# A change to a kernel

A Trainium2 kernel in raw Bass. Each change is traced through the code before it is run; then its result is given, and at the end why.

## The inputs

From the reference program:

~~~python
D_MODEL = 1024
BATCH = 1
SEQ = 2048
DEPTH = 1
CTX_LEN = 256
GRID_W = 64
EPS = 1e-6
D_RNN = 512
RNN_BLOCKS = 8
RNN_BLOCK_W = D_RNN // RNN_BLOCKS
RNN_CONV_W = 4
RNN_CONV_LEFT = 2
LRU_C = 8.0
HEAD_DIM = 64
N_Q_HEADS = 8
N_KV_HEADS = 2
Q_PER_KV = N_Q_HEADS // N_KV_HEADS
D_ATTN = N_Q_HEADS * HEAD_DIM
D_KV = N_KV_HEADS * HEAD_DIM
D_MIX = D_RNN + D_ATTN
D_IN = 2 * D_RNN + D_ATTN + 2 * D_KV
IN_SPLITS = (D_RNN, 2 * D_RNN, 2 * D_RNN + D_ATTN, 2 * D_RNN + D_ATTN + D_KV)
WINDOW = 128
BLOCK_Q = 128
ROPE_THETA = 10000.0
NEG_INF = -1e30
D_FF = 2816
FFN_CONV_W = 3
FFN_CONV_LEFT = 1
kernel_name = "hybrid_rglru_swa_convffn_dit_layer"
_drawn_inputs = setup_inputs
def setup_inputs(seed: int = 0) -> dict:
    key = jax.random.key(seed)
    ks = jax.random.split(key, 25)
    nrm = jax.random.normal
    f32 = jnp.float32
    a0 = jax.random.uniform(ks[14], (DEPTH, 2, D_RNN), f32, 0.9, 0.999)
    return {
        "x": nrm(ks[0], (BATCH, SEQ, D_MODEL), f32),
        "c": nrm(ks[1], (BATCH, D_MODEL), f32),
        "ctx": nrm(ks[2], (BATCH, CTX_LEN, D_MODEL), f32),
        "c_ctx": nrm(ks[3], (D_MODEL,), f32),
        "w_mod": nrm(ks[4], (DEPTH, D_MODEL, 6 * D_MODEL), f32) * (0.5 * D_MODEL ** -0.5),
        "b_mod": nrm(ks[5], (DEPTH, 6 * D_MODEL), f32) * 0.02,
        "norm1_g": 1.0 + 0.02 * nrm(ks[6], (DEPTH, D_MODEL), f32),
        "w_in": nrm(ks[7], (DEPTH, D_MODEL, D_IN), f32) * D_MODEL ** -0.5,
        "rnn_conv_w": nrm(ks[8], (DEPTH, RNN_CONV_W, D_RNN), f32) * RNN_CONV_W ** -0.5,
        "rnn_conv_b": nrm(ks[9], (DEPTH, D_RNN), f32) * 0.02,
        "lru_w_a": nrm(ks[10], (DEPTH, 2, RNN_BLOCKS, RNN_BLOCK_W, RNN_BLOCK_W), f32) * RNN_BLOCK_W ** -0.5,
        "lru_b_a": nrm(ks[11], (DEPTH, 2, D_RNN), f32) * 0.02,
        "lru_w_i": nrm(ks[12], (DEPTH, 2, RNN_BLOCKS, RNN_BLOCK_W, RNN_BLOCK_W), f32) * RNN_BLOCK_W ** -0.5,
        "lru_b_i": nrm(ks[13], (DEPTH, 2, D_RNN), f32) * 0.02,
        "lru_lam": jnp.log(a0) - jnp.log1p(-a0),
        "attn_sink": nrm(ks[15], (DEPTH, N_Q_HEADS), f32) * 0.5,
        "gn_rnn": 1.0 + 0.02 * nrm(ks[16], (DEPTH, D_RNN), f32),
        "gn_attn": 1.0 + 0.02 * nrm(ks[17], (DEPTH, D_ATTN), f32),
        "w_out": nrm(ks[18], (DEPTH, D_MIX, D_MODEL), f32) * D_MIX ** -0.5,
        "norm2_g": 1.0 + 0.02 * nrm(ks[19], (DEPTH, D_MODEL), f32),
        "w_up": nrm(ks[20], (DEPTH, D_MODEL, 2 * D_FF), f32) * D_MODEL ** -0.5,
        "ffn_conv_w": nrm(ks[21], (DEPTH, FFN_CONV_W, 2 * D_FF), f32) * FFN_CONV_W ** -0.5,
        "ffn_conv_b": nrm(ks[22], (DEPTH, 2 * D_FF), f32) * 0.02,
        "w_down": nrm(ks[23], (DEPTH, D_FF, D_MODEL), f32) * D_FF ** -0.5,
        "final_g": 1.0 + 0.02 * nrm(ks[24], (D_MODEL,), f32),
    }
def setup_inputs(seed=0):
    import zlib
    import numpy as np
    out = dict(_drawn_inputs(seed))
    spreads = {}
    factors = {'norm1_g': 8.0,
     'rnn_conv_b': 4.119,
     'lru_b_a': 27.051,
     'lru_b_i': 24.215,
     'attn_sink': 8.0,
     'gn_rnn': 23.481,
     'gn_attn': 25.645,
     'norm2_g': 8.0,
     'ffn_conv_b': 8.0,
     'final_g': 8.141}
    for name, (base, spread) in spreads.items():
        noise = np.random.default_rng([zlib.crc32(name.encode()), seed]).standard_normal(out[name].shape)
        drawn = base * np.exp(spread * noise) if base else spread * noise
        out[name] = __import__('jax').numpy.asarray(drawn.astype(out[name].dtype))
    for name, factor in factors.items():
        out[name] = (out[name] * factor).astype(out[name].dtype)
    return out
~~~

## The kernel

This version passes the check below. Parts that the changes do not touch are left out, as marked.

~~~python
from contextlib import ExitStack
import numpy as np
import concourse.bass as bass
from concourse import mybir
from concourse.alu_op_type import AluOpType as ALU
F32 = mybir.dt.float32
F32R = mybir.dt.float32r
BF16 = mybir.dt.bfloat16
ACT = mybir.ActivationFunctionType
AX_X = mybir.AxisListType.X
ds = bass.ds
P = 128
D = 1024
KD = D // P
S = 2048
L = 256
# ... lines 17 to 20 left out
RNN_TILES = D_RNN // P
D_ATTN = 512
HEAD = 64
N_HEADS = 8
N_KV = 2
PER_KV = N_HEADS // N_KV
SCALE = HEAD ** -0.5
# ... lines 28 to 31 left out
FT = D_FF // P
BQ = 128
NB = S // BQ
CH = 512
# ... lines 36 to 39 left out
class Kit:
    def __init__(self, nc, ctx):
        self.nc, self.ctx = nc, ctx
        self.psum = ctx.enter_context(nc.psum_tensor("psum", [P, 8, CH], F32))
        self.phase_sems = []
    def sem(self, name):
        self.phase_sems.append(self.nc.alloc_semaphore(name))
        return self.phase_sems[-1]
# ... lines 48 to 57 left out
def modulation_and_norm(k, a, hT_hi, hT_lo, keep, scratch):
    nc, psum = k.nc, k.psum
    ident, aff2 = keep["ident"], keep["aff2"]
    w_mod, b_mod, mod_rows = a["w_mod"], a["b_mod"], scratch["mod"]
    with ExitStack() as ctx:
        def sb(name, shape, dt=F32):
            return ctx.enter_context(nc.sbuf_tensor(name, shape, dt))
# ... lines 65 to 97 left out
        ROW_BANK, SMALL_BANK, TP_BANK = (0, 1), 2, (3, 4, 5, 6)
        PAIRS = T // (2 * P)
        CHUNKS = 6 * D // CH
        with nc.Block() as block:
# ... lines 102 to 112 left out
            def _(pool):
# ... lines 114 to 117 left out
                def bias(q, slot):
# ... lines 119 to 142 left out
            def _(act):
# ... lines 144 to 148 left out
                def pair(n, z, following):
# ... lines 150 to 156 left out
                    for kt in range(KD):
                        act.wait_ge(s_tp, n * KD + kt + 1)
                        act.wait_ge(s_lo, n * KD + kt + 1)
                        act.activation(t32[kt % 2][:], psum[:, TP_BANK[kt % 4], 0:2 * P], ACT.Identity,
                                       bias=aff1[:, z, 1, kt:kt + 1], scale=aff1[:, z, 0, kt:kt + 1]).then_inc(s_t32, 1)
# ... lines 162 to 171 left out
            def _(pe):
# ... lines 173 to 176 left out
                def chunk(q, slot, turn):
                    pe.wait_ge(s_row_out, q + 1)
                    pe.wait_ge(s_w[slot], turn * 16 + 16)
                    for kt in range(KD):
                        mm = pe.matmul(psum[0:2, ROW_BANK[slot], :], cond_silu[:, :, kt], w_slot[slot][:, kt, :], start=(kt == 0), stop=(kt == KD - 1))
# ... lines 182 to 186 left out
                def pair(n):
                    pe.wait_ge(s_xn, n * 2 + 2)
                    for kt in range(KD):
                        pe.wait_ge(s_t32, n * KD + kt + 1)
                        for j in range(2):
                            tp = pe.transpose(psum[:, TP_BANK[kt % 4], j * P:(j + 1) * P], x_slot[j][:, kt * P:(kt + 1) * P], ident[:])
# ... lines 193 to 204 left out
            def _(dve):
# ... lines 206 to 222 left out
                for z in range(2):
                    at = z * 2 * KD
# ... lines 225 to 247 left out
def input_projection(k, a, hT_hi, hT_lo, scratch):
    nc, psum = k.nc, k.psum
    w_in = a["w_in"]
    with ExitStack() as ctx:
        def sb(name, shape, dt=F32):
            return ctx.enter_context(nc.sbuf_tensor(name, shape, dt))
# ... lines 254 to 290 left out
        def chunks(with_ctx):
            return [(c, c * CH, CH) for c in range(NCH)] + ([(NCH, S, L)] if with_ctx else [])
        def bank(slot, c):
            return 4 * slot + c if c < NCH else 4 * (1 - slot) + 3
        with nc.Block() as block:
            @block.sync
            def _(sp):
                def load(m, slot, turn):
                    sp.wait_ge(s_lo, m + 1)
                    sp.dma_start(w_raw[slot][:], w_in[0, :, ds(m * P, P)].rearrange("(k p) n -> p k n", p=P)).then_inc(s_w[slot], 16)
                def body(sp, m, slot, turn, unit, with_ctx, rope, dram, row, nctx, nrope, last):
                    if not last:
                        load(m + 1, 1 - slot, None)
                    for c, t0, n in chunks(with_ctx):
                        if rope:
# ... lines 306 to 308 left out
                            dst = (ds(row * P, P), slice(t0, t0 + n))
                            sp.dma_start(scratch["qk_hi"][dst[0], dst[1]], cut_hi[half][:, 0:n].bitcast(F32)).then_inc(s_cut_stored[half], 16)
                            sp.dma_start(scratch["qk_lo"][dst[0], dst[1]], cut_lo[half][:, 0:n].bitcast(F32)).then_inc(s_cut_stored[half], 16)
                        else:
                            sp.wait_ge(s_stage, unit + c + 5)
                            sp.dma_start(dram[ds(row * P, P), t0:t0 + n], stage[c][:, 0:n]).then_inc(s_free[c], 16)
# ... lines 315 to 324 left out
            def _(pool):
                pool.sem_inc(s_lo, 2)
                def cut(m, slot):
                    pool.wait_ge(s_hi, m + 1)
                    nc.gpsimd.tensor_tensor(w_lo[slot][:], w_raw[slot][:], w_hi[slot][:].bitcast(F32), ALU.subtract).then_inc(s_lo, 1)
                def body(pool, m, slot, turn, unit, with_ctx, rope, dram, row, nctx, nrope, last):
# ... lines 331 to 335 left out
            def _(act):
# ... lines 337 to 342 left out
                def cut(slot, turn, units_before):
                    act.wait_ge(s_w[slot], turn * 16 + 16)
                    act.wait_ge(s_acc, units_before + 1)
                    act.activation(w_hi[slot][:], w_raw[slot][:], ACT.Copy).then_inc(s_hi, 1)
                def body(act, m, slot, turn, unit, with_ctx, rope, dram, row, nctx, nrope, last):
                    if not last:
                        cut(1 - slot, turn + slot, unit)
                    for c, t0, n in chunks(with_ctx):
                        act.wait_ge(s_acc, unit + c + 2)
                        act.wait_ge(s_free[c], ((m if c < NCH else nctx) + 1) * 16)
                        act.activation(stage[c][:, 0:n], psum[:, bank(slot, c), 0:n], ACT.Copy).then_inc(s_stage, 1)
# ... lines 354 to 356 left out
            def _(pe):
                def body(pe, m, slot, turn, unit, with_ctx, rope, dram, row, nctx, nrope, last):
                    pe.wait_ge(s_lo, m + 3)
                    for c, t0, n in chunks(with_ctx):
                        pe.wait_ge(s_stage, unit + c + 1)
                        for kt in range(KD):
                            for wp, hp in ((w_hi, hT_hi), (w_hi, hT_lo), (w_lo, hT_hi)):
                                mm = pe.matmul(psum[:, bank(slot, c), 0:n], wp[slot][:, kt, :], hp[:, kt, t0:t0 + n],
                                               start=(kt == 0 and wp is w_hi and hp is hT_hi), stop=(kt == KD - 1 and wp is w_lo))
                        mm.then_inc(s_acc, 1)
                walk(body)(pe)
            @block.vector
            def _(dve):
                dve.wait_ge(s_rope, 32)
                def rotated(dve, m, slot, turn, unit, with_ctx, rope, dram, row, nctx, nrope, last):
# ... lines 372 to 374 left out
                    for c, t0, n in chunks(with_ctx):
# ... lines 376 to 378 left out
                        if c < NCH:
                            nc.vector.tensor_tensor(turned[:], stage[c][:], cos[:, t0:t0 + n], ALU.mult).then_inc(s_step, 1)
                            nc.vector.stream_shuffle(swapped[:], stage[c][:], [(i + 16) % 32 for i in range(32)]).then_inc(s_step, 1)
                            dve.wait_ge(s_step, done + 2)
                            nc.vector.tensor_tensor(swapped[:], swapped[:], sin[:, t0:t0 + n], ALU.mult).then_inc(s_step, 1)
# ... lines 384 to 389 left out
                        nc.vector.tensor_tensor(cut_lo[half][:, 0:n], stage[c][:, 0:n], cut_hi[half][:, 0:n].bitcast(F32), ALU.subtract).then_inc(s_cut, 1)
                walk(rotated)(dve)
def mixers(k, a, keep, scratch):
    nc, psum = k.nc, k.psum
    ident = keep["ident"]
    GAP = 4
    LAT = L + GAP
    W = LAT + S
    KW = L + P + S + P
    SUB = 4
    HEADS = SUB * N_HEADS
# ... lines 401 to 419 stand in the diff
    with ExitStack() as ctx:
        def sb(name, shape, dt=F32):
            return ctx.enter_context(nc.sbuf_tensor(name, shape, dt))
        keys = sb("keys_hi_lo", [P, N_KV, KW], F32R)
# ... lines 424 to 431 stand in the diff
        oT = sb("oT", [P, CH])
        o_scaled = sb("o_scaled", [P, PER_KV, 2 * HEAD])
        o_tok = sb("o_tok", [P, D_ATTN])
        o_out = sb("o_out", [P, 4, P])
        ident_bf = sb("ident_bf", [P, P], BF16)
        mask_before, mask_after = sb("mask_before", [P, P], BF16), sb("mask_after", [P, P], BF16)
        mask_first, mask_last = sb("mask_first", [P, ROUNDS, P], BF16), sb("mask_last", [P, ROUNDS, P], BF16)
        sink = sb("sink", [P, N_HEADS])
        neg_sink = sb("neg_sink", [P, N_HEADS])
        row_max, neg_max, row_sum, sink_in, sink_exp, inv_sum = (
            [sb(f"{n}{i}", [P, N_HEADS]) for i in range(2)] for n in ("row_max", "neg_max", "row_sum", "sink_in", "sink_exp", "inv_sum"))
        gate_raw = sb("gate_raw", [P, 4, P])
        gate_hi, gate_lo = sb("gate_hi", [P, 4, P], F32R), sb("gate_lo", [P, 4, P], F32R)
        g_r = [sb("decay_gate0", [P, W + GAP]), sb("decay_gate1", [P, W + GAP])]
        g_i = [sb(f"input_gate{d}", [P, W]) for d in range(2)]
        th = [sb(f"tanh_half{d}", [P, W]) for d in range(2)]
        x_pad = g_r[1]
# ... lines 449 to 454 left out
        sem = k.sem
# ... lines 456 to 458 left out
        s_q = [sem(f"q_landed{i}") for i in range(2)]
        s_vraw = [sem(f"v_landed{i}") for i in range(2)]
        s_vt = sem("v_transposed")
        s_vhi = sem("v_hi_ready")
        s_misc = sem("shared_bank_taken")
# ... lines 464 to 470 stand in the diff
        s_tok, s_ssq, s_msq = sem("o_tok_ready"), sem("o_sumsq_ready"), sem("o_mean_square_ready")
        s_gbias, s_gelu_turn = sem("gate_biases_ready"), sem("gelu_square_seen")
        o_ssq, gate_bias = sb("o_ssq", [P, 1]), sb("gate_bias", [P, 4])
        s_ostored = sem("o_stored")
        s_gw, s_gwhi, s_gwlo = sem("gate_w_landed"), sem("gate_hi_ready"), sem("gate_lo_ready")
        s_gacc, s_gout = sem("gate_in_psum"), sem("gate_out")
        s_xr, s_xg = sem("xr_landed"), sem("xg_landed")
        s_pre, s_sg, s_gelu = sem("gelu_arg_ready"), sem("gelu_sigmoid_ready"), sem("gelu_ready")
        s_xi = sem("gated_x_ready")
        s_th, s_a, s_sq = sem("tanh_ready"), sem("decay_ready"), sem("sqrt_ready")
        s_v, s_hi, s_lo = sem("rnn_vector_step"), sem("xc_hi_ready"), sem("xc_lo_ready")
        s_y, s_ystored = sem("y_ready"), sem("y_stored")
# ... lines 483 to 492 stand in the diff
            with eng.Fori(0, ROUNDS - 1) as it:
                body(it, False)
            body(ROUNDS - 1, True)
        with nc.Block() as block:
            @block.sync
            def _(sp):
                rows = (("rnn_conv_w", 16), ("rnn_conv_b", 4), ("lru_b_a", 8), ("lru_b_i", 8), ("lru_lam", 8))
                at = 0
                for name, n in rows:
                    src = a[name][0] if name != "rnn_conv_b" else a[name]
                    sp.dma_start(par_rows[at:at + n, :], src.rearrange("a (j p) -> (a j) p", p=P)).then_inc(s_par, 16)
                    at += n
                def load_q(n, par_):
# ... lines 506 to 508 left out
                    for tile, top, low in ((q_same, hi, lo), (q_cross, lo, hi)):
# ... lines 510 to 518 left out
                def body(it, last):
                    for n in range(SUB):
                        sp.wait_ge(s_vt, it * SUB + n + 2)
                        load_v(ds(it * (SUB * P) + (n + 1) * P, P), (n + 1) % 2)
                        if not (last and n == SUB - 1):
                            sp.wait_ge(s_sc, it * HEADS + n * N_HEADS + 1)
                            load_q(it * SUB + n + 1, (n + 1) % 2)
                        if n:
                            store(it, n - 1)
                        if n == SUB - 1:
                            sp.wait_ge(s_y, it + 1)
                            sp.dma_start(scratch["mix"][ds(it * P, P), :], g_i[0][:, LAT:W]).then_inc(s_ystored, 16)
                    store(it, SUB - 1)
                def store(it, n):
                    sp.wait_ge(s_misc, event(it, "out", n) + 2)
                    sp.dma_start(scratch["mix"][D_RNN:D, ds(it * (SUB * P) + n * P, P)].rearrange("(f p) t -> p f t", p=P),
# ... lines 535 to 539 left out
            def _(pool):
# ... lines 541 to 547 left out
                def load_xr(it):
                    pool.dma_start(x_pad[:, 2:2 + L], scratch["xr"][ds(it * P, P), S:T]).then_inc(s_xr, 16)
# ... lines 550 to 557 left out
                nc.gpsimd.tensor_copy(ident_bf[:], ident[:]).then_inc(s_mask, 1)
# ... lines 559 to 573 left out
                def body(it, last):
# ... lines 575 to 581 left out
                    pool.wait_ge(s_gout, it * GATE_UNITS + GATE_UNITS + 4)
                    for d in range(2):
                        nc.gpsimd.tensor_tensor(g_i[d][:], g_i[d][:], xc[:], ALU.mult).then_inc(s_xi, 1)
# ... lines 585 to 595 left out
            def _(act):
                for kv in range(N_KV):
                    rows = slice(D_ATTN + kv * HEAD, D_ATTN + (kv + 1) * HEAD)
                    for half, src in ((0, scratch["qk_hi"]), (1, scratch["qk_lo"])):
                        dst = keys[half * HEAD:(half + 1) * HEAD, kv, :].bitcast(F32)
                        act.dma_start(dst[:, 0:L], src[rows, S:T]).then_inc(s_keys, 16)
                        act.dma_start(dst[:, L + P:L + P + S], src[rows, 0:S]).then_inc(s_keys, 16)
                act.dma_start(sink[:], a["attn_sink"].broadcast_to([P, N_HEADS])).then_inc(s_sink, 16)
# ... lines 604 to 606 left out
                act.activation(sp_e[:], sp_e[:], ACT.Exp, scale=-1.0).then_inc(s_parc, 1)
                act.sem_inc(s_gout, 4)
                act.sem_inc(s_exp, 2)
# ... lines 610 to 612 left out
                def body(it, last):
                    act.wait_ge(s_ystored, it * 16 + 16)
                    act.wait_ge(s_gap, it + 4)
                    act.wait_ge(s_gbias, it + 1)
                    for g in range(2):
                        for d in range(2):
                            bias = gate_bias[:, g * 2 + d:g * 2 + d + 1]
# ... lines 620 to 653 stand in the diff
                        if u in (1, 2):
                            d = u - 1
                            act.activation(th[d][:], g_r[d][:, 0:W], ACT.Tanh, scale=c_tanh[:, ds(it + d * RNN_TILES, 1)]).then_inc(s_th, 1)
                        if u in (3, 4):
                            d = u - 3
                            act.wait_ge(s_th, it * 2 + d + 1)
                            act.activation(g_r[d][:, 0:W], g_r[d][:, 0:W], ACT.Exp, scale=c_exp[:, ds(it + d * RNN_TILES, 1)]).then_inc(s_a, 1)
# ... lines 661 to 666 left out
            def _(pe):
                pe.wait_ge(s_par, 80)
                pe.transpose(psum[:, 7, 0:44], par_rows[:], ident[0:44, 0:44]).then_inc(s_parT, 1)
                def turn_v(e, slot, landed):
                    pe.wait_ge(s_vraw[slot], landed)
                    pe.wait_ge(s_misc, e + 1)
                    pe.transpose(psum[:, MISC, 0:P], v_raw[slot][:], ident[:]).then_inc(s_vt, 1)
# ... lines 674 to 679 left out
                def body(it, last):
                    pe.wait_ge(s_gwlo, it + 1)
                    pe.wait_ge(s_lo, it + 1)
                    pe.wait_ge(s_exp, it * HEADS + 2)
                    for g in range(2):
                        for d in range(2):
                            for c, t0, n in rnn_chunks():
# ... lines 687 to 696 stand in the diff
                            if h == 0:
                                pe.wait_ge(s_q[slot], (it * 2 + n // 2) * 64 + 64)
                            pe.wait_ge(s_exp, it * HEADS + u + 1)
# ... lines 700 to 741 stand in the diff
                                tp = pe.transpose(psum[:, MISC, f * P:(f + 1) * P], o_tok[:, f * P:(f + 1) * P], ident[:])
                            tp.then_inc(s_out, 1)
# ... lines 744 to 751 stand in the diff
                dve.sem_inc(s_ssq, 1)
                dve.sem_inc(s_msq, 1)
                for kv in range(N_KV):
                    for at in (L, L + P + S):
                        dve.memset(keys[:, kv, at:at + P].bitcast(F32), 0.0).then_inc(s_pads, 1)
                dve.memset(v_ring[:, 3, :, :].bitcast(F32), 0.0).then_inc(s_pads, 1)
                for t in (g_r[0], g_i[0], g_i[1]):
                    dve.memset(t[:, L:LAT], 0.5).then_inc(s_gap, 1)
# ... lines 760 to 762 left out
                dve.tensor_scalar(neg_sink[:], sink[:], -1.0, None, ALU.mult).then_inc(s_mx, 1)
# ... lines 764 to 785 left out
                def cut_v(slot_ap, count):
                    dve.wait_ge(s_vt, count + 1)
                    src = psum[:, MISC, 0:P].rearrange("p (g d) -> p g d", g=N_KV)
                    dve.tensor_copy(slot_ap[:, :, 0:HEAD], src).then_inc(s_vhi, 1)
                    dve.wait_ge(s_vhi, count + 1)
                    dve.tensor_tensor(slot_ap[:, :, HEAD:2 * HEAD], src, slot_ap[:, :, 0:HEAD].bitcast(F32), ALU.subtract).then_inc(s_misc, 1)
# ... lines 792 to 794 left out
                def convolve(it, done):
                    for at, n in ((0, 2), (2 + L, GAP), (2 + W, 1)):
                        dve.memset(x_pad[:, at:at + n], 0.0).then_inc(s_pad0, 1)
# ... lines 798 to 804 left out
                    dve.memset(x_pad[:, L:LAT], 0.5).then_inc(s_gap, 1)
# ... lines 806 to 808 left out
                def cut_x(it):
                    dve.tensor_copy(xc_hi[:], xc[:]).then_inc(s_hi, 1)
                    dve.wait_ge(s_hi, it + 1)
                    dve.tensor_tensor(xc_lo[:], xc[:], xc_hi[:].bitcast(F32), ALU.subtract).then_inc(s_lo, 1)
                def cut_gates(it):
                    dve.wait_ge(s_gw, it * 64 + 64)
                    dve.tensor_copy(gate_hi[:], gate_raw[:]).then_inc(s_gwhi, 1)
                    dve.wait_ge(s_gwhi, it + 1)
                    dve.tensor_tensor(gate_lo[:], gate_raw[:], gate_hi[:].bitcast(F32), ALU.subtract).then_inc(s_gwlo, 1)
                convolve(0, 0)
                cut_x(0)
                cut_gates(0)
# ... lines 821 to 844 stand in the diff
                            G = u // 4 - 1
                            n, kv = (G // 2) % 2, G % 2
                            cols = slice(kv * 4, kv * 4 + 4)
                            dve.wait_ge(s_ses, it * GROUPS + G + 1)
# ... lines 849 to 856 stand in the diff
                            dve.wait_ge(s_ssq, it * SUB + G // 2 + 1)
                            dve.tensor_tensor(o_scaled[:], psum[:, MISC, :].rearrange("p (h d) -> p h d", h=PER_KV),
                                              inv_sum[n][:, kv * 4:kv * 4 + 4].rearrange("p (h o) -> p h o", o=1).broadcast_to([P, PER_KV, 2 * HEAD]), ALU.mult).then_inc(s_misc, 1)
                            dve.wait_ge(s_misc, event(it, "turn", G) + 2)
                            dve.wait_ge(s_out, it * SUB + G // 2 + 1)
                            dve.tensor_tensor(o_tok[:, kv * 256:(kv + 1) * 256].rearrange("p (h d) -> p h d", h=PER_KV),
                                              o_scaled[:, :, 0:HEAD], o_scaled[:, :, HEAD:2 * HEAD], ALU.add).then_inc(s_tok, 1)
                            if kv == 1:
                                dve.wait_ge(s_tok, it * GROUPS + G + 1)
                                dve.wait_ge(s_msq, it * SUB + G // 2 + 1)
                                dve.tensor_tensor_reduce(o_scaled[:].rearrange("p h d -> p (h d)"), o_tok[:], o_tok[:], 1.0, 0.0, ALU.mult, ALU.add,
                                                         o_ssq[:]).then_inc(s_ssq, 1)
                                dve.wait_ge(s_ssq, it * SUB + G // 2 + 2)
                                dve.tensor_scalar(keep["msq_attn"][:, ds(it * SUB + G // 2, 1)], o_ssq[:], 1.0 / D_ATTN, EPS, ALU.mult, ALU.add).then_inc(s_msq, 1)
                        if u in (8, 11):
# ... lines 872 to 874 left out
                            dve.scalar_tensor_tensor(th[d][:], g_r[d][:, 0:W], 1.0, th[d][:], ALU.add, ALU.mult).then_inc(s_v, 1)
                        if u in (9, 12):
# ... lines 877 to 879 left out
                            dve.tensor_tensor(th[d][:], th[d][:], g_i[d][:], ALU.mult).then_inc(s_v, 1)
                        if u in (10, 13):
# ... lines 882 to 884 left out
                            def seq(t, t0, n):
                                return t[:, t0:t0 + n] if step == 1 else t[:, t0:t0 + n][:, ::-1]
                            end = g_i[d][:, L - 1:L] if d == 0 else g_i[d][:, 0:1]
                            dve.tensor_tensor_scan(seq(g_i[d], 0, L), seq(g_r[d], 0, L), seq(th[d], 0, L), 0.0, ALU.mult, ALU.add).then_inc(s_v, 1)
                            dve.wait_ge(s_v, base + 3 + 4 * d)
                            dve.tensor_tensor_scan(seq(g_i[d], LAT, S), seq(g_r[d], LAT, S), seq(th[d], LAT, S), end, ALU.mult, ALU.add).then_inc(s_v, 1)
                        if u == 14:
                            dve.wait_ge(s_v, base + 8)
                            dve.tensor_tensor(g_i[0][:, LAT:W], g_i[0][:, LAT:W], g_i[1][:, LAT:W], ALU.add).then_inc(s_v, 1)
                        if u == 15:
                            dve.wait_ge(s_v, base + 9)
                            dve.wait_ge(s_gelu, it + 1)
                            dve.tensor_tensor(g_i[0][:, LAT:W], g_i[0][:, LAT:W], gel[:], ALU.mult).then_inc(s_y, 1)
# ... lines 898 to 906 left out
def output_projection(k, a, x1, rstd2, keep, scratch):
    nc, psum = k.nc, k.psum
    with ExitStack() as ctx:
        def sb(name, shape, dt=F32):
            return ctx.enter_context(nc.sbuf_tensor(name, shape, dt))
# ... lines 912 to 919 left out
        part = [sb(f"rnn_part{i}", [P, CH]) for i in range(2)]
# ... lines 921 to 951 left out
        with nc.Block() as block:
# ... lines 953 to 1050 left out
            def _(pe):
                pe.wait_ge(s_gain, 32)
                pe.transpose(psum[:, SS_BANK, 0:KD], gain_rows[:], keep["ident"][0:KD, 0:KD]).then_inc(s_gainT, 1)
                def tile(n, s, first):
# ... lines 1055 to 1060 left out
                    for half in range(2):
                        pe.wait_ge(s_mid, n * 2 + half + 1)
                        for group in range(2):
                            for kt in range(group * RNN_TILES, (group + 1) * RNN_TILES):
                                if first and half == 0:
                                    pe.wait_ge(s_wlo, kt + 3)
                                at, end = kt == group * RNN_TILES, kt == (group + 1) * RNN_TILES - 1
# ... lines 1068 to 1070 left out
                                mm = pe.matmul(psum[:, 2 * half + group, :], mix_lo[s][:, kt, :], w_hi[:, kt, cols], start=False, stop=end)
# ... lines 1072 to 1113 left out
def modulate_x1(k, x1, rstd2, h2T_hi, h2T_lo, keep):
    nc, psum = k.nc, k.psum
    ident, aff2 = keep["ident"], keep["aff2"]
    QUADS = NB // 4
    with ExitStack() as ctx:
        xn = [ctx.enter_context(nc.sbuf_tensor(f"x1_norm{i}", [P, 4, 2 * P], F32)) for i in range(2)]
# ... lines 1120 to 1125 left out
        with nc.Block() as block:
# ... lines 1127 to 1134 left out
            def _(pe):
                with pe.Fori(0, QUADS) as q:
                    for kt in range(KD):
                        pe.wait_ge(s_xn, q * (KD // 2) + kt // 2 + 1)
                        pe.wait_ge(s_t32, q * KD + kt + 1)
                        for j in range(4):
                            tp = pe.transpose(psum[:, kt, j * P:(j + 1) * P], xn[kt // 2 % 2][:, j, (kt % 2) * P:(kt % 2 + 1) * P], ident[:])
# ... lines 1142 to 1161 left out
def up_projection(k, a, h2T_hi, h2T_lo, keep, scratch):
    nc, psum = k.nc, k.psum
    with ExitStack() as ctx:
        def sb(name, shape, dt=F32):
            return ctx.enter_context(nc.sbuf_tensor(name, shape, dt))
# ... lines 1167 to 1188 left out
        with nc.Block() as block:
# ... lines 1190 to 1256 left out
            def _(pe):
                pe.wait_ge(s_par, 64)
                for i in range(2):
                    tp = pe.transpose(psum[:, 7, i * 4 * FT:(i + 1) * 4 * FT], par_rows[i][:], keep["ident"][0:4 * FT, 0:4 * FT])
                tp.then_inc(s_parT, 1)
                pe.wait_ge(s_parc, 1)
                with pe.Fori(0, FT) as j:
                    for g in range(2):
                        pe.wait_ge(s_wlo, j * 2 + g + 3)
                        for c in range(NCH):
                            pe.wait_ge(s_evac, j * 8 + g * 4 + c + 1)
                            bank, cols = psum[:, 4 * g + c, :], slice(c * CH, (c + 1) * CH)
                            for kt in range(KD):
                                pe.matmul(bank, w_hi[g][:, kt, :], h2T_hi[:, kt, cols], start=(kt == 0), stop=False)
                                pe.matmul(bank, w_hi[g][:, kt, :], h2T_lo[:, kt, cols], start=False, stop=False)
                                mm = pe.matmul(bank, w_lo[g][:, kt, :], h2T_hi[:, kt, cols], start=False, stop=(kt == KD - 1))
# ... lines 1273 to 1301 left out
def down_projection(k, a, out, scratch):
    nc, psum = k.nc, k.psum
    with ExitStack() as ctx:
        def sb(name, shape, dt=F32):
            return ctx.enter_context(nc.sbuf_tensor(name, shape, dt))
# ... lines 1307 to 1336 left out
        with nc.Block() as block:
# ... lines 1338 to 1423 left out
            def _(pe):
                def tile(u, s, bank, first):
                    pe.wait_ge(s_gated, u + 1)
                    pe.wait_ge(s_lo, u + 3)
                    for kt in range(FT):
# ... lines 1429 to 1432 left out
                        mm = pe.matmul(psum[:, bank, :], a_lo[s][:, kt, :], w_hi[:, kt, :], start=False, stop=(kt == FT - 1))
# ... lines 1434 to 1492 left out
def build(nc, a, out):
    ctx = ExitStack()
    with ctx:
# ... lines 1496 to 1515 left out
        h2T_hi, h2T_lo = (h2T_life.enter_context(nc.sbuf_tensor(n, [P, KD, S], F32R)) for n in ("h2T_hi", "h2T_lo"))
# ... lines 1517 to 1548 left out
~~~

## The check

Each version is built for the chip and then run in the instruction-level simulator with its race detector on. The run must end, and the outputs must be finite and agree with the reference within bounds. A version can fail by a data race, a semaphore race, a deadlock, NaN or inf, wrong values, a read of memory that it has not written, or a refusal by the build. The simulator fills memory that was never written with NaN and refuses most reads of bytes that still belong to an earlier tile.

## Change 1, to the kernel above

~~~diff
--- before.py
+++ after.py
@@ -401,19 +401,17 @@
     GROUPS = SUB * N_KV
     ROUNDS = NB // SUB
     GATE_UNITS = 4 * (NCH + 1)
+    PACKETS = 5 * GROUPS
+    PV_AT, TURN_AT, SCALE_AT, OUT_AT, V_AT = 7, 8, 9, 14, 2
+    STEPS = HEADS + 7
     DVE_RNN = 13
     assert ROUNDS == RNN_TILES
     EVENTS = []
-    for u in range(HEADS + 5):
-        n8 = u % 8
-        if n8 == 1 and u < HEADS:
-            EVENTS.append(("v", u // 8))
-        if u >= 6 and (u - 6) % 4 == 0 and (u - 6) // 4 < GROUPS:
-            EVENTS.append(("pv", (u - 6) // 4))
-        if u >= 7 and (u - 7) % 4 == 0 and (u - 7) // 4 < GROUPS:
-            EVENTS.append(("turn", (u - 7) // 4))
-        if u >= 12 and (u - 12) % 8 == 0 and (u - 12) // 8 < SUB:
-            EVENTS.append(("out", (u - 12) // 8))
+    for u in range(STEPS):
+        for kind, first, every, count in (("v", V_AT, N_HEADS, SUB), ("pv", PV_AT, PER_KV, GROUPS),
+                                          ("turn", TURN_AT, PER_KV, GROUPS), ("out", OUT_AT, N_HEADS, SUB)):
+            if (u - first) % every == 0 and 0 <= (u - first) // every < count:
+                EVENTS.append((kind, (u - first) // every))
     PRE = 3
     def event(it, kind, index):
         return it * len(EVENTS) + EVENTS.index((kind, index)) + PRE
@@ -424,8 +422,8 @@
         q_same = [sb(f"q_hi_lo{i}", [P, N_HEADS, P], F32R) for i in range(2)]
         q_cross = [sb(f"q_lo_hi{i}", [P, N_HEADS, P], F32R) for i in range(2)]
         prob = [sb(f"prob{i}", [P, 5 * P]) for i in range(2)]
-        pT_hi = [sb(f"probT_hi{i}", [P, 5, PER_KV, P], F32R) for i in range(2)]
-        pT_lo = [sb(f"probT_lo{i}", [P, 5, PER_KV, P], F32R) for i in range(2)]
+        pT_hi = [sb(f"probT_hi{i}", [P, PER_KV, 5, P], F32R) for i in range(2)]
+        pT_lo = [sb(f"probT_lo{i}", [P, PER_KV, 5, P], F32R) for i in range(2)]
         v_raw = [sb(f"v_raw{i}", [P, P]) for i in range(2)]
         v_ctx = sb("v_ctx", [P, 2, N_KV, 2 * HEAD], F32R)
         v_ring = sb("v_ring", [P, 4, N_KV, 2 * HEAD], F32R)
@@ -464,7 +462,7 @@
         s_sc = sem("scores_ready")
         s_mx, s_nm = sem("row_max_ready"), sem("neg_max_ready")
         s_exp = sem("prob_ready")
-        s_pt = sem("prob_transposed")
+        s_pt, s_pttail = sem("prob_packet_transposed"), sem("prob_tail_transposed")
         s_pthi, s_ptlo = sem("probT_hi_ready"), sem("probT_lo_ready")
         s_pv, s_turn, s_out = sem("pv_ready"), sem("oT_turned"), sem("o_turned")
         s_sin, s_ses, s_den, s_inv = sem("sink_in_ready"), sem("sink_exp_ready"), sem("sum_ready"), sem("inv_sum_ready")
@@ -483,10 +481,12 @@
         s_pad0 = sem("x_pad_zeroed")
         s_gap = sem("gaps_filled")
         s_series = sem("series_step")
-        GATE_BANKS, S_BANK, PT_BANK, MISC = 4, (0, 2), 4, 6
-        PT = psum[:, PT_BANK:PT_BANK + 2, :].rearrange("p b c -> p (b c)")[:, 0:5 * P]
-        def S_cols(s, c0, c1):
-            return psum[:, S_BANK[s]:S_BANK[s] + 2, :].rearrange("p b c -> p (b c)")[:, c0:c1]
+        GATE_BANKS, PT_BANKS, MISC = (0, 1, 2, 3), (4, 5, 7), 6
+        S_SLOT = [psum[:, 2 * i:2 * i + 2, :].rearrange("p b c -> p (b c)")[:, P:6 * P] for i in range(2)]
+        def packets_of(w):
+            return [w // 4 * 5 + p for p in ((0,), (1,), (2,), (3, 4))[w % 4]]
+        def packet_of(tile, Q):
+            return tile[Q // 5 % 2][:].rearrange("p h b q -> p (h b q)")[:, (Q % 5) * CH:(Q % 5 + 1) * CH]
         def rnn_chunks():
             return [(0, 0, L)] + [(1 + c, LAT + c * CH, CH) for c in range(NCH)]
         def rounds(eng, body):
@@ -620,34 +620,37 @@
                             for c, t0, n in rnn_chunks():
                                 v = (g * 2 + d) * (NCH + 1) + c
                                 act.wait_ge(s_gacc, it * GATE_UNITS + v + 1)
-                                act.activation((g_r, g_i)[g][d][:, t0:t0 + n], psum[:, v % GATE_BANKS, 0:n], ACT.Sigmoid, bias=bias).then_inc(s_gout, 1)
+                                act.activation((g_r, g_i)[g][d][:, t0:t0 + n], psum[:, GATE_BANKS[v % 4], 0:n], ACT.Sigmoid, bias=bias).then_inc(s_gout, 1)
                     act.wait_ge(s_pre, it * 3 + 3)
                     act.activation(gel[:], gel[:], ACT.Sigmoid, scale=GELU_C).then_inc(s_sg, 1)
-                    for u in range(HEADS + 5):
-                        if u < HEADS:
-                            s, h, n = u % 2, u % 8, (u // 8) % 2
-                            act.wait_ge(s_nm, it * HEADS + u + 1)
-                            act.wait_ge(s_pt, it * HEADS + u + 1)
-                            act.activation(prob[s][:], S_cols(s, P, 6 * P), ACT.Exp, bias=neg_max[n][:, h:h + 1], scale=SCALE,
-                                           accum_out=row_sum[n][:, h:h + 1]).then_inc(s_exp, 1)
+                    for u in range(STEPS):
+                        if 3 <= u < HEADS + 3:
+                            for Q in packets_of(u - 3):
+                                act.wait_ge(s_pt, it * PACKETS + Q + 1)
+                                act.wait_ge(s_pv, it * GROUPS + Q // 5 + 1)
+                                act.activation(packet_of(pT_hi, Q), psum[:, PT_BANKS[Q % 3], :], ACT.Copy).then_inc(s_pthi, 1)
                         if 1 <= u <= HEADS:
                             w = u - 1
-                            G = w // 4
-                            act.wait_ge(s_pt, it * HEADS + w + 3)
-                            act.wait_ge(s_pv, it * GROUPS + G + 1)
-                            act.activation(pT_hi[G % 2][:, :, w % 4, :], PT.rearrange("p (b q) -> p b q", q=P), ACT.Copy).then_inc(s_pthi, 1)
+                            s, h, n = w % 2, w % 8, (w // 8) % 2
+                            act.wait_ge(s_nm, it * HEADS + w + 1)
+                            if w % 4 == 1 and w > 4:
+                                act.wait_ge(s_pt, it * PACKETS + w // 4 * 5)
+                            elif w >= 2:
+                                act.wait_ge(s_pttail, it * 3 * GROUPS + (w - 2) // 4 * 3 + (w - 2) % 4 + 1)
+                            act.activation(prob[s][:], S_SLOT[s], ACT.Exp, bias=neg_max[n][:, h:h + 1], scale=SCALE,
+                                           accum_out=row_sum[n][:, h:h + 1]).then_inc(s_exp, 1)
                         if u % 4 == 0 and 4 <= u <= HEADS:
                             G = u // 4 - 1
                             n, kv = (G // 2) % 2, G % 2
                             act.wait_ge(s_sin, it * GROUPS + G + 1)
                             act.activation(sink_exp[n][:, kv * 4:kv * 4 + 4], sink_in[n][:, kv * 4:kv * 4 + 4], ACT.Exp).then_inc(s_ses, 1)
-                        if u >= 6 and (u - 6) % 4 == 0 and (u - 6) // 4 < GROUPS:
-                            G = (u - 6) // 4
+                        if u >= PV_AT and (u - PV_AT) % 4 == 0 and (u - PV_AT) // 4 < GROUPS:
+                            G = (u - PV_AT) // 4
                             act.wait_ge(s_pv, it * GROUPS + G + 3)
                             act.wait_ge(s_turn, it * GROUPS + G + 1)
                             act.activation(oT[:], psum[:, MISC, :], ACT.Copy).then_inc(s_misc, 1)
-                        if u >= 12 and (u - 12) % 8 == 0 and (u - 12) // 8 < SUB:
-                            n = (u - 12) // 8
+                        if u >= OUT_AT and (u - OUT_AT) % 8 == 0:
+                            n = (u - OUT_AT) // 8
                             act.wait_ge(s_out, it * SUB + n + 2)
                             act.wait_ge(s_ostored, (it * SUB + n) * 16 + 16)
                             act.activation(o_out[:].rearrange("p f t -> p (f t)"), psum[:, MISC, :], ACT.Copy).then_inc(s_misc, 1)
@@ -687,10 +690,10 @@
                                 v = (g * 2 + d) * (NCH + 1) + c
                                 pe.wait_ge(s_gout, it * GATE_UNITS + v + 1)
                                 for i, (wt, xt) in enumerate(((gate_hi, xc_hi), (gate_hi, xc_lo), (gate_lo, xc_hi))):
-                                    mm = pe.matmul(psum[:, v % GATE_BANKS, 0:n], wt[:, g * 2 + d, :], xt[:, t0:t0 + n], start=(i == 0), stop=(i == 2))
+                                    mm = pe.matmul(psum[:, GATE_BANKS[v % 4], 0:n], wt[:, g * 2 + d, :], xt[:, t0:t0 + n], start=(i == 0), stop=(i == 2))
                                 mm.then_inc(s_gacc, 1)
                     pe.wait_ge(s_gout, it * GATE_UNITS + GATE_UNITS + 4)
-                    for u in range(HEADS + 5):
+                    for u in range(STEPS):
                         if u < HEADS:
                             s, h, n = u % 2, u % 8, u // 8
                             kv, slot = h // PER_KV, n % 2
@@ -700,42 +703,49 @@
                             local = ds(it * (SUB * P) + n * P + L, 3 * P)
                             before = mask_first[:, ds(it, 1), :].rearrange("p o c -> p (o c)") if n == 0 else mask_before[:]
                             after = mask_last[:, ds(it, 1), :].rearrange("p o c -> p (o c)") if n == SUB - 1 else mask_after[:]
-                            pe.matmul(S_cols(s, P, 4 * P), q_same[slot][:, h, :], keys[:, kv, local], start=True, stop=False)
-                            pe.matmul(S_cols(s, P, 4 * P), q_cross[slot][:, h, :], keys[:, kv, local], start=False, stop=False)
-                            pe.matmul(S_cols(s, P, 2 * P), ident_bf[:], before, start=False, stop=False)
-                            pe.matmul(S_cols(s, 3 * P, 4 * P), ident_bf[:], after, start=False, stop=True)
-                            pe.matmul(S_cols(s, 4 * P, 6 * P), q_same[slot][:, h, :], keys[:, kv, 0:L], start=True, stop=False)
-                            pe.matmul(S_cols(s, 4 * P, 6 * P), q_cross[slot][:, h, :], keys[:, kv, 0:L], start=False, stop=True).then_inc(s_sc, 1)
-                        if 1 <= u <= HEADS:
-                            w = u - 1
+                            band, context = S_SLOT[s][:, 0:3 * P], S_SLOT[s][:, 3 * P:5 * P]
+                            pe.matmul(band, q_same[slot][:, h, :], keys[:, kv, local], start=True, stop=False)
+                            pe.matmul(band, q_cross[slot][:, h, :], keys[:, kv, local], start=False, stop=False)
+                            pe.matmul(band[:, 0:P], ident_bf[:], before, start=False, stop=False)
+                            pe.matmul(band[:, 2 * P:3 * P], ident_bf[:], after, start=False, stop=True)
+                            pe.matmul(context, q_same[slot][:, h, :], keys[:, kv, 0:L], start=True, stop=False)
+                            pe.matmul(context, q_cross[slot][:, h, :], keys[:, kv, 0:L], start=False, stop=True).then_inc(s_sc, 1)
+                        if 2 <= u < HEADS + 2:
+                            w = u - 2
                             pe.wait_ge(s_exp, it * HEADS + w + 3)
-                            pe.wait_ge(s_ptlo, it * HEADS + w + 1)
                             for b in range(5):
-                                tp = pe.transpose(PT[:, b * P:(b + 1) * P], prob[w % 2][:, b * P:(b + 1) * P], ident[:])
-                            tp.then_inc(s_pt, 1)
-                        if u % 8 == 1 and u < HEADS:
+                                i = w % 4 * 5 + b
+                                Q = w // 4 * 5 + i // 4
+                                if i % 4 == 0:
+                                    pe.wait_ge(s_ptlo, it * PACKETS + Q + 1)
+                                tp = pe.transpose(psum[:, PT_BANKS[Q % 3], i % 4 * P:(i % 4 + 1) * P], prob[w % 2][:, b * P:(b + 1) * P], ident[:])
+                                if i % 4 == 3:
+                                    tp.then_inc(s_pt, 1)
+                                elif b == 4:
+                                    tp.then_inc(s_pttail, 1)
+                        if u % 8 == V_AT and u < HEADS:
                             n = u // 8
                             slot = (n + 1) % 2
                             turn_v(event(it, "v", n), slot, (it * 2 + n // 2) * 16 + (32 if slot == 1 else 48))
-                        if u >= 6 and (u - 6) % 4 == 0 and (u - 6) // 4 < GROUPS:
-                            G = (u - 6) // 4
+                        if u >= PV_AT and (u - PV_AT) % 4 == 0 and (u - PV_AT) // 4 < GROUPS:
+                            G = (u - PV_AT) // 4
                             n, kv = G // 2, G % 2
-                            pe.wait_ge(s_ptlo, it * HEADS + 4 * G + 5)
+                            pe.wait_ge(s_ptlo, it * PACKETS + 5 * G + 8)
                             e = event(it, "pv", G)
                             pe.wait_ge(s_misc, e + 1)
                             for b in range(5):
                                 v_b = v_ring[:, (n - 1 + b) % 4, kv, :] if b < 3 else v_ctx[:, b - 3, kv, :]
                                 for pT in (pT_hi, pT_lo):
-                                    mm = pe.matmul(psum[:, MISC, :], v_b, pT[G % 2][:, b, :, :], start=(b == 0 and pT is pT_hi), stop=(b == 4 and pT is pT_lo))
+                                    mm = pe.matmul(psum[:, MISC, :], v_b, pT[G % 2][:, :, b, :], start=(b == 0 and pT is pT_hi), stop=(b == 4 and pT is pT_lo))
                             mm.then_inc(s_pv, 1)
-                        if u >= 7 and (u - 7) % 4 == 0 and (u - 7) // 4 < GROUPS:
-                            G = (u - 7) // 4
+                        if u >= TURN_AT and (u - TURN_AT) % 4 == 0 and (u - TURN_AT) // 4 < GROUPS:
+                            G = (u - TURN_AT) // 4
                             pe.wait_ge(s_misc, event(it, "turn", G) + 1)
                             for h in range(PER_KV):
                                 tp = pe.transpose(psum[:, MISC, h * P:(h + 1) * P], oT[:, h * P:(h + 1) * P], ident[:])
                             tp.then_inc(s_turn, 1)
-                        if u >= 12 and (u - 12) % 8 == 0 and (u - 12) // 8 < SUB:
-                            n = (u - 12) // 8
+                        if u >= OUT_AT and (u - OUT_AT) % 8 == 0:
+                            n = (u - OUT_AT) // 8
                             pe.wait_ge(s_tok, it * GROUPS + 2 * n + 2)
                             pe.wait_ge(s_misc, event(it, "out", n) + 1)
                             for f in range(4):
@@ -744,8 +754,7 @@
                 rounds(pe, body)
             @block.vector
             def _(dve):
-                dve.sem_inc(s_ptlo, 1)
-                dve.sem_inc(s_pt, 2)
+                dve.sem_inc(s_ptlo, 3)
                 dve.sem_inc(s_pv, 2)
                 dve.sem_inc(s_turn, 1)
                 dve.sem_inc(s_out, 1)
@@ -821,24 +830,23 @@
                 gate_biases(0)
                 def body(it, last):
                     base = it * DVE_RNN + 4
-                    for u in range(HEADS + 5):
+                    for u in range(STEPS):
                         if u < HEADS:
                             s, h, n = u % 2, u % 8, (u // 8) % 2
                             dve.wait_ge(s_sc, it * HEADS + u + 1)
-                            dve.reduce_max(row_max[n][:, h:h + 1], S_cols(s, P, 6 * P), AX_X).then_inc(s_mx, 1)
+                            dve.reduce_max(row_max[n][:, h:h + 1], S_SLOT[s], AX_X).then_inc(s_mx, 1)
                             dve.wait_ge(s_mx, it * HEADS + u + 2)
                             dve.tensor_scalar(neg_max[n][:, h:h + 1], row_max[n][:, h:h + 1], -SCALE, neg_sink[:, h:h + 1], ALU.mult, ALU.min).then_inc(s_nm, 1)
                             if u % 4 == 3:
                                 kv = h // 4
                                 dve.wait_ge(s_nm, it * HEADS + u + 1)
                                 dve.tensor_tensor(sink_in[n][:, kv * 4:kv * 4 + 4], sink[:, kv * 4:kv * 4 + 4], neg_max[n][:, kv * 4:kv * 4 + 4], ALU.add).then_inc(s_sin, 1)
-                        if 1 <= u <= HEADS:
-                            w = u - 1
-                            G = w // 4
-                            dve.wait_ge(s_pthi, it * HEADS + w + 1)
-                            dve.tensor_tensor(pT_lo[G % 2][:, :, w % 4, :], PT.rearrange("p (b q) -> p b q", q=P),
-                                              pT_hi[G % 2][:, :, w % 4, :].bitcast(F32), ALU.subtract).then_inc(s_ptlo, 1)
-                        if u % 8 == 1 and u < HEADS:
+                        if 3 <= u < HEADS + 3:
+                            for Q in packets_of(u - 3):
+                                dve.wait_ge(s_pthi, it * PACKETS + Q + 1)
+                                dve.tensor_tensor(packet_of(pT_lo, Q), psum[:, PT_BANKS[Q % 3], :],
+                                                  packet_of(pT_hi, Q).bitcast(F32), ALU.subtract).then_inc(s_ptlo, 1)
+                        if u % 8 == V_AT and u < HEADS:
                             n = u // 8
                             cut_v(v_ring[:, (n + 1) % 4], it * SUB + n + 3)
                         if u % 4 == 1 and 5 <= u <= HEADS + 1:
@@ -849,8 +857,8 @@
                             dve.tensor_tensor(inv_sum[n][:, cols], sink_exp[n][:, cols], row_sum[n][:, cols], ALU.add).then_inc(s_den, 1)
                             dve.wait_ge(s_den, it * GROUPS + G + 1)
                             dve.reciprocal(inv_sum[n][:, cols], inv_sum[n][:, cols]).then_inc(s_inv, 1)
-                        if u >= 7 and (u - 7) % 4 == 0 and (u - 7) // 4 < GROUPS:
-                            G = (u - 7) // 4
+                        if u >= SCALE_AT and (u - SCALE_AT) % 4 == 0 and (u - SCALE_AT) // 4 < GROUPS:
+                            G = (u - SCALE_AT) // 4
                             n, kv = (G // 2) % 2, G % 2
                             dve.wait_ge(s_turn, it * GROUPS + G + 2)
                             dve.wait_ge(s_inv, it * GROUPS + G + 1)
~~~

### Trace

1. Hunks in order.
- Constants: `PACKETS` = 40, `STEPS` = 39 (`HEADS` = 32, `GROUPS` = 8). `EVENTS` is rebuilt with v at 2, pv at 7, turn at 8, out at 14.
- `pT_hi` and `pT_lo` become `[P, PER_KV, 5, P]`, same size.
- New semaphore `s_pttail`.
- `PT_BANKS` = (4, 5, 7), `S_SLOT` replaces `S_cols`, new helpers `packets_of` and `packet_of`.
- ScalarE: packet copies at u-3, Exp at u-1 with new waits, `oT` and `o_out` copies moved.
- TensorE: transposes at u-2 into packets, PV reads `pT[:, :, b, :]`.
- VectorE seeds: `s_ptlo` 3, the `s_pt` seed removed.
- VectorE: `pT_lo` per packet, `cut_v` at `V_AT`, scaling at `SCALE_AT` = 9.

2. Events per round: v at u = 2, 10, 18, 26; pv at 7, 11, …, 35; turn at 8, 12, …, 36; out at 14, 22, 30, 38. That is 24 events, as before. No two share a step: v and out are 2 mod 4 but differ mod 8, pv is 3 mod 4, turn is 0 mod 4. The order begins v0, pv0, turn0, v1, pv1, turn1, out0, pv2. Each event increments `s_misc` once: `cut_v`, the `oT` copy, the `o_scaled` multiply, the `o_out` copy. With the `< SUB` bound dropped, `(u - OUT_AT) % 8 == 0` still gives n = 0..3 only, since u ≤ 38.

3. Layout. `S_SLOT[i]` covers columns 128..768 of banks 2i and 2i+1. `band` is 128..512 of the first bank and `context` is 0..256 of the second, so each matmul stays in one bank. TensorE has i = w%4·5 + b in 0..19, local packet i//4, column block i%4. The flat position in `(h b q)` is (h·5+b)·128 = i·128, matching `packet_of`. PV reads `[:, :, b, :]`, 4 × 128 = 512 columns in (h, q) order, as before.

4. Increments. In a group, head 0 completes packet 0 (i=3) with tail i=4; head 1 completes packet 1 (i=7), tail i=9; head 2 completes packet 2 (i=11), tail i=14; head 3 completes packets 3 (i=15) and 4 (i=19) with no tail. `s_pt` gains 40 a round and `s_pttail` 24 = `3 * GROUPS`. `packets_of` names the same packets. The copy wait `s_pt ≥ it*40+Q+1` with no seed means packet Q is complete, and all its columns are written by then.

5. Does Exp overwrite `prob[s]` before head w-2 is transposed?
- w=2: `s_pttail ≥ 1`, tail of head 0. w=3: 2. w=4: (2//4)·3+2+1 = 3, head 2.
- w=5: `s_pt ≥ 5`, packet 4, the last transpose of head 3. w=6: 3+0+1 = 4, head 4.
- w=29: `s_pt ≥ 35`, packet 34, head 27. w=31: 21+1+1 = 23, head 29.
- w=0, 1 have no wait. In round it ≥ 1 ScalarE earlier waited `s_pt ≥ (it-1)*40+40` for packet 39, the last transpose of head 31. The Trainium skill, "TensorE: Matmul & The Clock Gate", states that matmuls start and end in program order, so head 30 is covered too.
All of these close.

6. Bank reuse. TensorE starts packet Q after `s_ptlo ≥ it*40+Q+1`; with seed 3 the subtraction of packet Q-3 is complete, and it uses the same bank Q%3. That subtraction waited on `s_pthi`, so the ScalarE read is also complete, and the two readers never overlap. While packet Q is copied, TensorE writes Q+1 or Q+2, other banks. Across rounds 40%3 = 1: packet 39 is bank 4, and next round's packet 0 is bank 4 with a wait covering only packet 37. Packet 1 goes to bank 5 (last use 37), packet 2 to bank 7 (last use 38, wait covers 39). Is packet 0 exposed to the VectorE read of packet 39? At u=35 TensorE ran PV of G=7 behind `s_ptlo ≥ it*40+43`, which is 40 subtractions in the round, packet 39 included. That wait precedes the next round on the TensorE queue and closes the gap.

7. PV and `pT` slots. `5*G+8` minus seed 3 is 5G+5 subtractions, through packet 5G+4, the whole group. The ScalarE copy waits `s_pv ≥ it*8+G+1`; with seed 2, PV of G-2 is complete, the last reader of slot G%2. The VectorE write to `pT_lo` follows through `s_pthi`. Group parity continues across rounds because 8 is even.

8. Bank 7 is new for packets; it also holds the parameter transpose `psum[:, 7, 0:44]`. The reader lies in left-out lines. The printed VectorE body follows its setup, and packet 2 is written after several Exp steps that depend on VectorE `s_nm`, so nothing printed shows an overlap. Gate banks 0..3 are unchanged: `s_exp ≥ it*32+2` covers all Exp of the previous round, and those follow every `reduce_max`.

9. Deadlock? Score u waits Exp(u-2), ScalarE step u-1, which needs `s_nm` of u-2 and transposes of head u-4 (TensorE step u-2). Before it in that step ScalarE copies packets of head u-4. Transposes at step u need Exp(u-2) and the subtraction of Q-3: for head 3 (u=5), Q=4 needs packet 1, VectorE step 4, copied in ScalarE step 4 from TensorE step 3. Head 4 (u=6), Q=5 needs packet 2, step 5. PV of G at 4G+7 needs packet 5G+4 at step 4G+6. The copy of packet 5G (step 4G+3) needs PV(G-2) at step 4G-1. No cycle.
The `s_misc` chain: turn0 (TensorE 8) needs the `oT` copy (ScalarE 7); v1 (10) needs scaling at VectorE 9; pv1 (11) needs `cut_v` at VectorE 10; out0 (14) needs VectorE 13, which also gives `s_tok` 2; pv2 (15) needs ScalarE 14. VectorE step u first waits `s_sc` of u, issued at the head of TensorE step u. The last: turn7 at 36, scaling 37, out3 at 38. Scaling G=2 at 17 waits `s_out` ≥ 2, out0 at 14. Every wait points to an earlier step.

10. `v_ring`. v n at 8n+2 writes slot (n+1)%4, which block n-3+… last read as slot (m-1)%4 with m = n-2; block n-1 reads slots n-2, n-1, n, not n+1. PV of block n-2 ends at 8n-5, earlier in the `s_misc` chain. PV of block n at 8n+7 follows v n in the chain. Across rounds PV7 precedes v0 as an event.

11. Statistics, parity n. The sink Exp for G sits at ScalarE step 4G+4, right after Exp of w=4G+3 in the same step, as the code orders them. VectorE reads `row_sum` after `s_ses` only. The Trainium skill, "Tile"-independent page "PSUM — Partial Sum Buffer", states that the ScalarE queue is strict FIFO, and the sink Exp is issued after the last Exp; before the change one step lay between them in numbering but the order was the same. `neg_max` is rewritten 16 heads later, behind `s_sc`, which follows Exp(u-2). `inv_sum[n]` of G is read at 4G+9 and rewritten at 4G+21. `sink_in` is rewritten at 4G+19 after VectorE waited `s_ses` at 4G+5. The Sync queue's `load_q` wait on `s_sc` and `load_v` wait on `s_vt` keep their counts; `load_q(n+1)` is issued after v n-1 and is needed at 8n+8.

12. No certain fault was found. The riskiest new access is packet 0 of a new round in bank 4, closed by `pe.wait_ge(s_ptlo, it * PACKETS + 5 * G + 8)` at G=7. Smaller risks are the adjacent Exp and sink Exp for `row_sum` and the unseen bank 7 reader. The version is expected to pass.

Verdict before the run: it passes the check (chance of passing: 72 in 100).

### Result

The version passed the check.

## Why change 1 passed

A near version failed with a data race:

~~~text
PsumBankConflict: PSUM bank conflict (core 0): DVE READ(psum) and the earlier PE WRITE(psum) both use PSUM bank 1, partitions 0-31, and nothing orders them: the earlier instruction is PE instruction #1807 and engine DVE is only synchronized with PE instructions through #1801.
Prior Instruction I-4295 :  PE Matmult out=[dt.float32@psum_set+768:[[4096, 128], [1, 256]]] in=[dt.float32r@keys_hi_lo_set:[[5120, 128], [1, 256]], dt.float32r@q_lo_hi0_set+128:[[1024, 128], [1, 128]]] start_tensor_calc=False stop_tensor_calc=True tile_size=(128, 128) tile_position=(0, 0)  update:S[scores_ready]++1
[cut]
~~~

From that version to this one (the hunks that bear on the fault; 10 others are left out):

~~~diff
--- before.py
+++ after.py
@@ -481,10 +482,10 @@
         s_gap = sem("gaps_filled")
         s_series = sem("series_step")
-        GATE_BANKS, MISC = (0, 1, 2, 7), 6
-        S_AREA = psum[:, 0:3, :].rearrange("p b c -> p (b c)")
-        PT_AREA = psum[:, 3:6, :].rearrange("p b c -> p (b c)")
-        S_SLOT = (S_AREA[:, P:6 * P], S_AREA[:, 6 * P:11 * P])
-        S_LOCAL, S_CTX = (0, 2 * P), (3 * P, 0)
-        PT_SLOT = (PT_AREA[:, 0:5 * P], PT_AREA[:, 7 * P:12 * P])
+        GATE_BANKS, PT_BANKS, MISC = (0, 1, 2, 3), (4, 5, 7), 6
+        S_SLOT = [psum[:, 2 * i:2 * i + 2, :].rearrange("p b c -> p (b c)")[:, P:6 * P] for i in range(2)]
+        def packets_of(w):
+            return [w // 4 * 5 + p for p in ((0,), (1,), (2,), (3, 4))[w % 4]]
+        def packet_of(tile, Q):
+            return tile[Q // 5 % 2][:].rearrange("p h b q -> p (h b q)")[:, (Q % 5) * CH:(Q % 5 + 1) * CH]
         def rnn_chunks():
             return [(0, 0, L)] + [(1 + c, LAT + c * CH, CH) for c in range(NCH)]
@@ -701,6 +704,5 @@
                             before = mask_first[:, ds(it, 1), :].rearrange("p o c -> p (o c)") if n == 0 else mask_before[:]
                             after = mask_last[:, ds(it, 1), :].rearrange("p o c -> p (o c)") if n == SUB - 1 else mask_after[:]
-                            at = S_LOCAL[s]
-                            band, context = S_SLOT[s][:, at:at + 3 * P], S_SLOT[s][:, S_CTX[s]:S_CTX[s] + L]
+                            band, context = S_SLOT[s][:, 0:3 * P], S_SLOT[s][:, 3 * P:5 * P]
                             pe.matmul(band, q_same[slot][:, h, :], keys[:, kv, local], start=True, stop=False)
                             pe.matmul(band, q_cross[slot][:, h, :], keys[:, kv, local], start=False, stop=False)
~~~

The place most at risk is the sharing of PSUM banks between the two score slots. The Trainium skill, "PSUM — Partial Sum Buffer", states that two engines on one bank and quadrant collide even at different columns, so the guard must go by bank.

The near version cut both slots from three banks: `S_SLOT = (S_AREA[:, P:6 * P], S_AREA[:, 6 * P:11 * P])`. Slot 0 covers flat columns 128 to 768, slot 1 covers 768 to 1408, so bank 1 holds both. With `S_CTX` 0 for slot 1, its context matmul writes 256 columns at offset 768, as the message prints (`psum_set+768`, `q_lo_hi0_set+128`, head 1). The VectorE read is cut from the message. It is likely the `reduce_max` of head 0, whose `s_sc` wait covers only head 0's matmuls. The six instructions #1802 to #1807 match one head's six score matmuls.

This version uses `psum[:, 2 * i:2 * i + 2, :]`: banks 0 and 1 for slot 0, banks 2 and 3 for slot 1, the same separation that `S_BANK` (0, 2) gave the passing kernel. Reuse of a slot is held by `pe.wait_ge(s_exp, it * HEADS + u + 1)`, seed 2. The transposes move to whole-bank packets in (4, 5, 7), guarded by `s_ptlo` with seed 3.

On a chip. No chip run of this version is shown, and a pass in the simulator leaves that open.

The trace in hindsight. The forecast was right. Steps 3, 6, 7 and 9 decided it. Step 3 gave each slot its own banks, but step 12 named bank 4 as riskiest; the near version broke on the score slots. Step 10, "last read … with m = n-2": slot (n+1)%4 equals (m-1)%4 for m = n+2 mod 4, so n-2 holds. Step 8, "covers all Exp": `s_exp ≥ it*32+2` with seed 2 is right. Step 9, "Every wait points to an earlier step", is false: VectorE step u waits `s_sc` from the same step u. Step 8 rested on left-out lines for bank 7, step 11 on queue order for `row_sum`; the pass settles both for the simulator only.

To carry over. When PSUM buffers are repacked so that one engine writes slot k+1 while another reads slot k, convert each slot's columns to bank numbers and check that no bank is shared; disjoint columns in one bank are not enough.
